# Normalised token-mixing layer with residual, then convolutional gated feed-forward with residual

A Trainium2 kernel in raw Bass, and a series of changes to it. Each change is traced through the code, then its result is given.

The kernel runs a token-mixing layer with RMS normalisation and residual, then a feed-forward layer whose 528 slots in `TABLE` are either "up" products or "down" products. The fp32 operands of the weight products are split by the scalar and vector engines into a high and a low part, and the tensor engine adds three products of the parts in PSUM. Down sums with index d below 183 go to `bank[GROUP + d % GROUP]`; `take_down` on the scalar engine copies each into a `stage` or `stage_end` buffer, and gpsimd adds that buffer into `out_t` by an accumulating DMA. The last two sums, d = 182 and d = 183 (the latter summed in banks 0 and 1), end differently: sync loads the partial output into `part_sum`, the vector engine adds the banks to it, and sync stores `last_out`. Counting semaphores order all of this: `slot_done` for finished slots, `down_out` for copies, `added` and `stage_free` for landed additions.

## The inputs

The reference program's inputs, by name, type and shape:

~~~text
x: float32 [1, 512, 2048]
g_mix: float32 [1, 2048]
w_in: float32 [1, 2048, 11264]
g_q: float32 [1, 128]
g_k: float32 [1, 128]
lb_logits: float32 [2, 1024]
g_hg_out: float32 [1, 128]
p_a: float32 [1, 1024, 2048]
p_b: float32 [1, 1024, 2048]
w_o: float32 [1, 2048, 2048]
g_ffn: float32 [1, 2048]
w_up: float32 [1, 2048, 11264]
conv_w: float32 [1, 3, 11264]
conv_b: float32 [1, 11264]
w_down: float32 [1, 5632, 2048]
~~~

## The kernel

This version passes the check below. Parts that the changes do not touch are left out, as marked.

~~~python
import numpy as np
import concourse.bass as bass
from concourse import mybir
F32 = mybir.dt.float32
F32R = mybir.dt.float32r
I32 = mybir.dt.int32
ALU = mybir.AluOpType
ACT = mybir.ActivationFunctionType
P = 128
SEQ = 512
DM = 2048
KT = DM // P
HEADS = 8
FF = 5632
FT = FF // P
EPS = 1e-6
SCALE = float(P) ** -0.5
MASKED = -(2.0 ** 100)
UK = 8
UC = UK * P
WSLOTS = 4
LEAD = 2
NB = SEQ // P
LEVELS = 7
HEAD_UNITS = 22
HEAD_TILES = 11
HEADS_PER_BODY = 2
# ... lines 28 to 31 left out
GROUP = 4
START2 = UNITS1
START3 = START2 + UNITS2
START4 = START3 + UNITS3
HALF = SEQ // 2
KP = KT // 2
CYCLE = KP + GROUP
RING = 6
SC = 4 * P
WC = 7 * P
GROUPS_F = [[0, 1]] + [list(range(4 * g + 2, 4 * g + 6)) for g in range(10)] + [[FT - 2, FT - 1]]
STAGES, END_STAGES, END = 2, 8, 168
LAST = 2
def feed_forward_slots():
    def whole(c, g):
        nonlocal d
        d += 1
        return (c, d - 1, GROUPS_F[g], True, True)
    slots, d = [], 0
    for f in range(FT):
        slots += [("up", f, kp) for kp in range(KP)]
        if 2 <= f < 6:
            slots += [("down", [whole(c, 0), whole(c + 1, 0)]) for c in range(4 * (f - 2), 4 * (f - 1), 2)]
        elif f >= 6:
            slots += [("down", [whole(c, (f - 2) // 4)]) for c in range((f - 2) % 4 * 4, (f - 2) % 4 * 4 + 4)]
    def pair(c):
        nonlocal d
        d += 2
        return [("down", [(c, d - 2, GROUPS_F[10], True, False)]),
                ("down", [(c, d - 2, GROUPS_F[11], False, True), (c + 1, d - 1, GROUPS_F[11], True, False)]),
                ("down", [(c + 1, d - 1, GROUPS_F[10], False, True)])]
    slots += pair(8)
    slots += [("down", [whole(c, 11), whole(c + 1, 11)]) for c in range(0, 8, 2)]
    return slots + pair(10) + pair(12) + pair(14)
TABLE = feed_forward_slots()
SLOTS = len(TABLE)
LOOP0, BODY, LOOPS = 56, 96, 4
LOOP_END = LOOP0 + LOOPS * BODY
UPS = [sum(t[0] == "up" for t in TABLE[:n]) for n in range(SLOTS + 1)]
START_F = [TABLE.index(("up", f, 0)) for f in range(FT)]
assert SLOTS == 528 and TABLE[LOOP0] == ("up", 6, 0) and TABLE[LOOP_END] == ("up", 38, 0)
DOWNS = sorted((d, c) for t in TABLE if t[0] == "down" for c, d, _, _, last in t[1] if last)
# ... lines 74 to 77 left out
PRODUCTS = [(A11, B11, 0, 0), (S2, T2, 0, 1), (A12, B21, 1, 0), (S4, B22, 1, 1),
# ... lines 79 to 82 left out
ROW = [0, 512, 896, 1152, 1280]
P_MIX, P_FFN, P_CONV = 0, KT, 2 * KT
P_LB0 = P_CONV + 2 * FT * 4
P_LB1 = P_LB0 + HEADS
P_GQ = P_LB1 + HEADS
P_GK, P_GH = P_GQ + 1, P_GQ + 2
NPAR = P_GQ + 3
EXP_LN_SET, SIGMOID_SET = 6, 2
DVE_STEPS1, ACT_STEPS1 = 110, 18
class Steps:
    def __init__(self, eng, sem):
        self.eng, self.sem, self.base, self.n = eng, sem, 0, 0
    def did(self, ins):
        ins.then_inc(self.sem, 1)
        self.n += 1
    def wait(self, back=0):
        self.eng.wait_ge(self.sem, self.base + (self.n - back))
def build_program(nc, x_t, wstream, wslots, params, out_t):
    gates_dram = nc.dram_tensor("gates_scratch", (KT, 2, P, SEQ), F32, kind="Internal").ap()
    base = (nc.sbuf_base + 63) // 64 * 64
    T = SEQ * 4
    def sb(name, cols, at, dt=F32):
        return nc.alloc_sbuf_tensor_at(name, [P, cols], dt, offset=base + at)
# ... lines 106 to 122 left out
    NZ = ROW[4]
# ... lines 124 to 129 left out
    S = sb("S", NB * SEQ, at)
# ... lines 131 to 154 left out
    K = 1024
# ... lines 156 to 159 left out
    VC = 7 * HALF
    kp_at = [R2 + 8 * VC * j for j in range(4)] + [32 * K, R1, R1 + 32 * K, R1 + 14 * K]
    v_hi = [sb(f"v_hi{j}", VC, a, F32R) for j, a in enumerate(kp_at)]
    v_lo = [sb(f"v_lo{j}", VC, a + 4 * VC, F32R) for j, a in enumerate(kp_at)]
    assert 32 * K + 8 * VC + T <= R1 and kp_at[3] + 8 * VC + 4 * T <= R4 and R1 + 64 * K == R2
    vr_at = [R4 - 4 * T, R4 - 2 * T, tile[2]]
    v_raw = [sb(f"v_raw{j}", 2 * SEQ, a) for j, a in enumerate(vr_at)]
    t_raw = sb("t_raw", 4 * HALF, c0)
    assert c0 + 2 * T <= c1
    s_at = [R1 + 28 * K, R1 + 60 * K, R4 - 4 * T, R4 - 2 * T] + [R4 + 2 * T * j for j in range(4)]
    s_hi = [sb(f"s_hi{j}", SEQ, a, F32R) for j, a in enumerate(s_at)]
    s_raw = [sb(f"s_raw{j}", SEQ, a + T) for j, a in enumerate(s_at)]
    s_lo = [sb(f"s_lo{j}", SEQ, a + T, F32R) for j, a in enumerate(s_at)]
    PAD = 2
    a_pad = [sb("a_gate", SEQ + PAD, tile[8]), sb("a_val", SEQ + PAD, tile[8] + T + 32)]
    y_gate, y_val = sb("y_gate", SEQ, tile[10] + 64), sb("y_val", SEQ, tile[11] + 64)
    stage = [sb(f"stage{j}", SEQ, c0 + 64 + T * j) for j in range(STAGES)]
    assert c0 + 64 + STAGES * T <= c1
    stage_end = [sb(f"stage_end{j}", SEQ, R2 + T * j) for j in range(END_STAGES)]
    part_sum = sb("part_sum", LAST * SEQ, R2 + T * END_STAGES)
    last_out = sb("last_out", LAST * SEQ, R2 + T * (END_STAGES + LAST))
    u_sum, v_sum, g_sum = sb("u_sum", HALF, 28 * K), sb("v_sum", HALF, 29 * K), sb("g_sum", SEQ, 30 * K)
    r_tok4 = sb("r_tok4", SEQ, 46 * K)
    c0 = c1
    ones = sb("ones", P, c0)
    c0 += 4 * P
    par = sb("par", NPAR, c0)
    c0 = (c0 + 4 * NPAR + 31) // 32 * 32
    lb = sb("lb", 4 * HEADS, c0)
    c0 += 16 * HEADS
    gq_s = sb("gq_s", 1, c0)
    wait_cell = sb("wait_cell", 1, c0 + 32)
    first_cell = sb("first_cell", 1, c0 + 64)
    c0 += 96
    assert base + c0 <= nc.sbuf_usable_end
    ntri, nones, nmask = (sb(n, P, tile[j]) for j, n in enumerate(("ntri", "nones", "nmask")))
    bank = [nc.alloc_psum_tensor(f"bank{j}", [P, SEQ], F32) for j in range(8)]
    Z = bank[2:6]
    misc_a, misc_b = bank[6], bank[7]
    BANKS2, BANKS3 = [2, 3, 4, 5], [6, 7]
    sem = nc.alloc_semaphore
# ... lines 201 to 228 left out
    h_sq_ready, v_raw_ready, t_step, t_ready, v_hi_ready, v_ready = (
        sem("h_sq_ready"), sem("v_raw_ready"), sem("t_step"), sem("t_ready"), sem("v_hi_ready"), sem("v_ready"))
    w4_in = [sem(f"w4_in{j}") for j in range(RING)]
    w4_step, w4_sums, w4_hi_ready, w4_ready, slot_done = (
        sem("w4_step"), sem("w4_sums"), sem("w4_hi_ready"), sem("w4_ready"), sem("slot_done"))
    p1_ready, up_out, first_out, a_ready, dve4_step = (
        sem("p1_ready"), sem("up_out"), sem("first_out"), sem("a_ready"), sem("dve4_step"))
    pad_ready, conv_start, conv_ready, silu_ready = (
        sem("pad_ready"), sem("conv_start"), sem("conv_ready"), sem("silu_ready"))
    s_raw_ready, s_hi_ready, s_ready = sem("s_raw_ready"), sem("s_hi_ready"), sem("s_ready")
    down_out = sem("down_out")
    added = [sem(f"added{j}") for j in range(STAGES + END_STAGES)]
    stage_free = sem("stage_free")
    part_sum_in, half_done, last_ready, last_stored = (
        sem("part_sum_in"), sem("half_done"), sem("last_ready"), sem("last_stored"))
    act_step, dve_step = sem("act_step"), sem("dve_step")
    def cols(t, j, n=SEQ):
        return t[:, bass.ds(j * n, n)] if not isinstance(j, int) else t[:, j * n:(j + 1) * n]
    def col(t, j):
        return t[:, bass.ds(j, 1)] if not isinstance(j, int) else t[:, j:j + 1]
    def place(n):
        if isinstance(n, int):
            return n, n % RING, n // RING + 1
        i, c = n
        at_ = LOOP0 + c
        return i * BODY + at_, at_ % RING, i * (BODY // RING) + (at_ // RING + 1)
    def entry(n):
        return TABLE[n] if isinstance(n, int) else TABLE[LOOP0 + n[1]]
    def later(n, k):
        return n + k if isinstance(n, int) else (n[0], n[1] + k)
    def is_up(n):
        return entry(n)[0] == "up"
    def exists(n):
        return not isinstance(n, int) or n < SLOTS
    def ups_before(n):
        return UPS[n] if isinstance(n, int) else n[0] * (UPS[LOOP0 + BODY] - UPS[LOOP0]) + UPS[LOOP0 + n[1]]
    def group_of(n, f):
        return f if isinstance(n, int) else n[0] * 8 + f
    def stage_of(d):
        if d < END:
            return stage[d % STAGES], added[d % STAGES], 16 * (d // STAGES + 1)
        j = (d - END) % END_STAGES
        return stage_end[j], added[STAGES + j], 16 * ((d - END) // END_STAGES + 1)
    def down_of(n, d):
        return d if isinstance(n, int) else n[0] * 32 + d
    def diagonal(m):
        a = S[:, 0:1]
        if m == 0:
            return bass.AP(tensor=a.tensor, offset=a.offset, ap=[list(a.ap[0]), [SEQ + P, NB], [1, P]])
        return bass.AP(tensor=a.tensor, offset=a.offset + m,
                       ap=[list(a.ap[0]), [SEQ + P, NB], [2 * m, 64 // m], [1, m]])
    def halves(t, m, c=SEQ):
        return t[:, 0:c].rearrange("p (g two r) -> p g two r", two=2, r=m)
    LEVEL_AT = {0: (0, 0), 1: (0, 256), 2: (1, 0), 3: (1, 256), 4: (0, 0), 5: (0, 256), 6: (1, 0)}
    ROUND = [(0, 1, 2, 3), (4, 5, 6)]
    with nc.Block() as block:
        @block.sync
        def _(sp_):
            def load_unit(n, slot):
                sp_.dma_start(w_raw[slot][:, :], wstream[n, :, :]
                              if isinstance(n, int) else wstream[bass.ds(n, 1), :, :]
                              .rearrange("o p c -> (o p) c")).then_inc(w_in_slot[slot], 16)
            def load_slot(n, ring):
                sp_.dma_start(w4_raw[ring][:, 0:SC], wslots[n, :, :]
                              if isinstance(n, int) else wslots[bass.ds(n, 1), :, :]
                              .rearrange("o p c -> (o p) c")).then_inc(w4_in[ring], 16)
            XC = KT * SEQ // 8
            sp_.dma_start(par[:, :], params).then_inc(par_in, 16)
            load_unit(0, 0)
            for e in range(8):
                sp_.dma_start(x_in[:, e * XC:(e + 1) * XC], x_t[:, e * XC:(e + 1) * XC]).then_inc(x_arrived[e], 16)
                if e == 2:
                    load_unit(1, 1)
            load_unit(2, 2)
            load_unit(3, 3)
            with sp_.Fori(1, START4 // WSLOTS) as r:
                for slot in range(WSLOTS):
                    sp_.wait_ge(unit_done, r * WSLOTS + (slot + 1))
                    load_unit(r * WSLOTS + slot, slot)
            for n in range(RING):
                sp_.wait_ge(unit_done, WSLOTS + START4 - WSLOTS + min(n, WSLOTS - 1) + 1)
                load_slot(n, n)
            with sp_.Fori(0, SLOTS // RING - 1) as r:
                for ring in range(RING):
                    sp_.wait_ge(slot_done, r * RING + (ring + 1))
                    load_slot(r * RING + (RING + ring), ring)
            _, c = DOWNS[-LAST]
            d = max(d for d, c_ in DOWNS[:-LAST] if c_ >= c)
            for e in range(d + 1 - STAGES, d + 1):
                _, done, value = stage_of(e)
                sp_.wait_ge(done, value)
            sp_.wait_ge(slot_done, SLOTS - RING)
            sp_.dma_start(part_sum[:, :], out_t[:, c * SEQ:]).then_inc(part_sum_in, 16)
            sp_.wait_ge(last_ready, 1)
            sp_.dma_start(out_t[:, c * SEQ:(c + 1) * SEQ], last_out[:, 0:SEQ]).then_inc(last_stored, 16)
            for half in range(2):
                at_ = SEQ + HALF * half
                sp_.wait_ge(last_ready, 2 + half)
                sp_.dma_start(out_t[:, c * SEQ + at_:c * SEQ + at_ + HALF],
                              last_out[:, at_:at_ + HALF]).then_inc(last_stored, 16)
            sp_.wait_ge(last_stored, 16 * 3)
        @block.gpsimd
        def _(pool):
            n = 0
            def step(ins):
                nonlocal n
                ins.then_inc(const_step, 1)
                n += 1
                pool.wait_ge(const_step, n)
            step(pool.memset(ones[:, :], 1.0))
            step(pool.memset(nones[:, :], -1.0))
            step(pool.memset(nmask[:, :], MASKED))
            step(pool.affine_select(out=ident[:, :], in_=ones[:, :], compare_op=ALU.is_equal, fill=0.0,
# ... lines 342 to 363 left out
            def load_gates(c, j):
                src = gates_dram[c, :, :, :] if isinstance(c, int) else \
                    gates_dram[bass.ds(c, 1), :, :, :].rearrange("o a p c -> (o a) p c")
                pool.dma_start(g_in[j][:, :].rearrange("p (a c) -> p a c", a=2),
                               src.rearrange("a p c -> p a c")).then_inc(gate_in[j], 16)
# ... lines 369 to 377 left out
            with pool.Fori(0, KT // 2 - 1) as r:
                for j in range(2):
                    pool.wait_ge(tile_out, r * 2 + (2 + TILES3 + j + 1))
                    pool.dma_start(cols(out_t, r * 2 + j), hb[j][:, :]).then_inc(h_stored[j], 16)
                    pool.dma_start(xr[j][:, :], cols(x_t, r * 2 + (j + 2))).then_inc(xr_in[j], 16)
            for j in range(2):
                c = KT - 2 + j
                pool.wait_ge(tile_out, 2 + TILES3 + c + 1)
                pool.dma_start(cols(out_t, c), hb[j][:, :]).then_inc(h_stored[j], 16)
            for j in range(2):
                pool.wait_ge(h_stored[j], 16 * KT // 2)
            pool.sem_inc(stage_free, STAGES)
            seen = 0
            for d, c in DOWNS[:-LAST]:
                buf, done, _ = stage_of(d)
                pool.wait_ge(down_out, GROUP + d + 1)
                pool.dma_start(out_t[:, c * SEQ:(c + 1) * SEQ], buf[:, :], accum_op=ALU.add).then_inc(done, 16)
                while seen < (d if d < END else d - END_STAGES + 2):
                    _, done, value = stage_of(seen)
                    pool.wait_ge(done, value)
                    pool.sem_inc(stage_free, 1)
                    seen += 1
            for d in range(seen, len(DOWNS) - LAST):
                _, done, value = stage_of(d)
                pool.wait_ge(done, value)
        @block.scalar
        def _(act):
            steps = Steps(act, act_step)
            def split_hi(n, slot, arrived):
                act.wait_ge(w_in_slot[slot], arrived)
                act.wait_ge(unit_done, n + 1)
                act.activation(w_hi[slot][:, :], w_raw[slot][:, :], ACT.Copy).then_inc(w_hi_ready, 1)
            def split_ahead(start, i, body, p):
                q = p + LEAD
                if isinstance(i, int):
# ... lines 413 to 421 left out
            XC = KT * SEQ // 4
            def squares(c):
                act.activation(x_sq[:, c * XC:(c + 1) * XC], x_in[:, c * XC:(c + 1) * XC],
                               ACT.Square).then_inc(x_sq_ready, 1)
# ... lines 426 to 441 left out
            def load_tables(table_set):
                act.add_instruction(mybir.InstLoadActFuncSet(name=nc.get_next_instruction_name(),
                                                             act_func_set_id=table_set, engine=act.engine))
            def inv_sqrt_start(ready, value, done):
                act.wait_ge(ready, value)
                steps.did(act.activation(rs[:, :], ms[:, :], ACT.Ln))
                steps.wait()
                act.activation(rs[:, :], rs[:, :], ACT.Exp, scale=-0.5).then_inc(done, 1)
            def squares_of(x, hi):
                steps.did(act.activation(sq[:, :], x, ACT.Square))
                steps.wait()
                act.activation(hi[:, :], sq[:, :], ACT.Copy).then_inc(sq_hi_ready, 1)
            def phase1_body(i):
                for hh in range(HEADS_PER_BODY):
                    def per(a, b):
                        return i * (HEADS_PER_BODY * a) + (hh * a + b)
                    def tile_ready(t):
                        act.wait_ge(tile_out, per(HEAD_TILES, 2 + t + 1))
# ... lines 460 to 535 left out
            YC = GROUP * SEQ
# ... lines 537 to 555 left out
            def tile3(c):
                i = c // 2
                act.wait_ge(tile_out, 2 + TILES3 + c + 1)
                if c % 2 == 0 and i >= 3:
                    act.wait_ge(v_ready, i - 2)
                at_ = SEQ * (1 - c % 2)
                act.activation(v_raw[i % 3][:, at_:at_ + SEQ], hb[c % 2][:, :], ACT.Copy,
                               scale=col(par, P_FFN + c)).then_inc(v_raw_ready, 1)
                act.activation(sq[:, :], hb[c % 2][:, :], ACT.Square).then_inc(h_sq_ready, 1)
            def hi_kp(i):
                act.wait_ge(t_ready, i + 1)
                act.activation(v_hi[i][:, 0:3 * HALF], v_raw[i % 3][:, 0:3 * HALF], ACT.Copy)
                act.activation(v_hi[i][:, 3 * HALF:VC], t_raw[:, :], ACT.Copy).then_inc(v_hi_ready, 1)
            def hi_slot(n):
                if exists(n):
                    at_, ring, loads = place(n)
                    if is_up(n):
                        act.wait_ge(w4_sums, ups_before(n) + 1)
                    else:
                        act.wait_ge(w4_in[ring], loads * 16)
                    width = WC if is_up(n) else SC
                    act.activation(w4_hi[ring][:, 0:width], w4_raw[ring][:, 0:width], ACT.Copy).then_inc(w4_hi_ready, 1)
            for i in range(KP - 1):
                for p in range(4):
# ... lines 580 to 593 left out
            def p1_copy(n, f):
                act.wait_ge(slot_done, place(n)[0] - n_since(n, f))
                if f > 1:
                    act.wait_ge(first_out, 1)
                    act.wait_ge(up_out, group_of(n, f - 1))
                elif f > 0:
                    act.wait_ge(up_out, 1)
                b0 = 4 * (f == 1)
                act.activation(g_sum[:, 0:HALF], bank[b0][:, 0:HALF], ACT.Copy).then_inc(p1_ready, 1)
            def n_since(n, f):
                return (n if isinstance(n, int) else LOOP0 + n[1]) - (START_F[f] + KP)
            def conv_term(n, f, which):
                fn = group_of(n, f)
                act.wait_ge(a_ready, fn * 2 + (which + 1))
                if f > 0:
                    act.wait_ge(s_raw_ready, fn)
                at_ = fn * 4 + (P_CONV + 4 * FT * which)
                act.activation((y_gate, y_val)[which][:, :], a_pad[which][:, PAD:PAD + SEQ], ACT.Identity,
                               scale=col(par, at_ + 2), bias=col(par, at_ + 3)).then_inc(conv_start, 1)
            def silu(n, f):
                act.wait_ge(conv_ready, group_of(n, f + 1))
                act.activation(y_gate[:, :], y_gate[:, :], ACT.Silu).then_inc(silu_ready, 1)
            def s_high(n, f):
                act.wait_ge(s_raw_ready, group_of(n, f + 1))
                act.activation(s_hi[f % 8][:, :], s_raw[f % 8][:, :], ACT.Copy).then_inc(s_hi_ready, 1)
            def take_down(n, d, slots_done):
                act.wait_ge(slot_done, slots_done)
                if d < END:
                    act.wait_ge(stage_free, down_of(n, d + 1))
                elif d >= END + END_STAGES:
                    act.wait_ge(stage_free, STAGES + d - END_STAGES + 1)
                act.activation(stage_of(d)[0][:, :], bank[GROUP + d % GROUP][:, :], ACT.Copy).then_inc(down_out, 1)
            act.sem_inc(down_out, GROUP)
            def position(n):
# ... lines 628 to 669 left out
                if 6 <= f < FT - 1:
                    if q == KP:
                        p1_copy(n, f)
                    if q == KP + 1:
                        take_down(n, d0, slots_done)
                    if q == KP + 2:
                        conv_term(n, f, 0)
                        take_down(n, d0 + 1, slots_done)
                    if q == KP + 3:
                        conv_term(n, f, 1)
                if f == FT - 1:
                    if q == KP:
                        p1_copy(n, f)
                        conv_term(n, f, 0)
                        conv_term(n, f, 1)
                        silu(n, f)
                    if q == KP + 2:
                        s_high(n, f)
                    if KP < q <= CYCLE:
                        take_down(n, d0 + q - KP - 1, slots_done)
                    if q > CYCLE:
                        for c, d, _, _, last in TABLE[n - 1][1]:
                            if last and d < len(DOWNS) - LAST:
                                take_down(n, d, slots_done)
            for n in range(LOOP0):
                position(n)
            with act.Fori(0, LOOPS) as i:
                for c in range(BODY):
                    position((i, c))
            for n in range(LOOP_END, SLOTS):
                position(n)
        @block.vector
        def _(dve):
            steps = Steps(dve, dve_step)
            def split_lo(n, slot):
                dve.wait_ge(w_hi_ready, n + 1)
                dve.tensor_tensor(w_lo[slot][:, :], w_raw[slot][:, :], w_hi[slot][:, :].bitcast(F32),
                                  ALU.subtract).then_inc(w_ready, 1)
            def split_ahead(start, i, body, p):
                q = p + LEAD
                if isinstance(i, int):
                    n = start + i * body + q
                    if WSLOTS < n < START4:
                        split_lo(n, n % WSLOTS)
                else:
                    split_lo(i * body + (start + q), q % WSLOTS)
# ... lines 716 to 718 left out
            steps.did(dve.tensor_tensor(lb[:, 0:HEADS], par[:, P_LB0:P_LB0 + HEADS],
                                        par[:, P_LB1:P_LB1 + HEADS], ALU.max))
            steps.wait()
            for j, at_ in enumerate((P_LB0, P_LB1)):
                dve.tensor_tensor(lb[:, (2 + j) * HEADS:(3 + j) * HEADS], par[:, at_:at_ + HEADS],
                                  lb[:, 0:HEADS], ALU.subtract).then_inc(lb_max, 1)
            XC = KT * SEQ // 4
# ... lines 726 to 751 left out
            steps.wait()
            dve.tensor_tensor(sq[:, :], x_sq[:, 0:SEQ], x_sq[:, SEQ:2 * SEQ], ALU.add).then_inc(sumsq_ready, 1)
            dve.wait_ge(lb_exp, 1)
            steps.did(dve.tensor_tensor(lb[:, 2 * HEADS:3 * HEADS], lb[:, 0:HEADS], lb[:, HEADS:2 * HEADS], ALU.add))
# ... lines 756 to 761 left out
            STEPS0 = steps.n
            def mean_square(psum, width, done):
                dve.tensor_scalar(ms[:, :], psum[:, :], 1.0 / width, EPS, ALU.mult, ALU.add).then_inc(done, 1)
            def newton(st, out):
                st.did(dve.tensor_tensor(tmp[:, :], rs[:, :], rs[:, :], ALU.mult))
                st.wait()
                st.did(dve.tensor_tensor(tmp[:, :], tmp[:, :], ms[:, :], ALU.mult))
                st.wait()
                st.did(dve.tensor_scalar(tmp[:, :], tmp[:, :], -0.5, 1.5, ALU.mult, ALU.add))
                st.wait()
                st.did(dve.tensor_tensor(out, tmp[:, :], rs[:, :], ALU.mult))
                st.wait()
            rms_steps = Steps(dve, rms_step)
            def token_mean(k, psum):
                dve.wait_ge(rms_sum, k)
                mean_square(psum, DM, rms_ms)
            def token_factor(k, out):
                dve.wait_ge(rms_rs, k)
                newton(rms_steps, out)
            def level(L):
                m = 1 << L
                X = halves(xl[:, L * SEQ:(L + 1) * SEQ], m)
                F_, G_ = halves(pre, m), halves(suf, m)
                Q, K = halves(qn, m), halves(kn, m)
# ... lines 786 to 815 left out
            def last_gate(i, hh):
                def before(a):
                    return i * (HEADS_PER_BODY * a) + hh * a
                dve.wait_ge(gate_stored[1], before(32) - 16)
                dve.wait_ge(unit_done, before(HEAD_UNITS) + WSLOTS)
                dve.tensor_tensor(g_out[1][:, :], bank[(hh * HEAD_TILES - 1) % 2][:, :], r_tok[:, :],
                                  ALU.mult).then_inc(tile_out, 1)
            def phase1_body(i):
                for hh in range(HEADS_PER_BODY):
                    def per(a, b):
                        return i * (HEADS_PER_BODY * a) + (hh * a + b)
                    def take(t, out):
                        dve.wait_ge(unit_done, per(HEAD_UNITS, WSLOTS + 2 * t + 2))
                        b = t if late and t < 4 else (hh * HEAD_TILES + t) % 2
                        dve.tensor_tensor(out, bank[b][:, :], r_tok[:, :], ALU.mult).then_inc(tile_out, 1)
                    def normed(k, x, gain):
                        dve.wait_ge(rs_ready, per(3, k))
                        newton(steps, tmp[:, :])
                        return dve.scalar_tensor_tensor(out=x, in0=x, scalar=gain, in1=tmp[:, :],
                                                        op0=ALU.mult, op1=ALU.mult)
                    def squares_lo(k):
                        dve.wait_ge(sq_hi_ready, per(3, k))
                        dve.tensor_tensor(sq_lo[:, :], sq[:, :], sq_hi[k == 3][:, :].bitcast(F32),
                                          ALU.subtract).then_inc(sq_ready, 1)
                    def gate_out(t):
                        j = (t - 7) % 2
                        stores = per(32, 16 * ((t - 7) // 2))
                        if not isinstance(stores, int) or stores:
                            dve.wait_ge(gate_stored[j], stores)
                        take(t, g_out[j][:, :])
# ... lines 846 to 960 left out
            YC = GROUP * SEQ
# ... lines 962 to 969 left out
            with dve.Fori(0, KT // 2) as i:
                for c in range(2):
                    for p in range(2):
# ... lines 973 to 979 left out
                        if p == 1:
                            mr = cols(m_raw, i * 2 + c)
                            dve.wait_ge(tile_out, i * 4 + (2 + TILES2 + 2 * c + 2))
                            dve.tensor_tensor(mr, tmp[:, :], og[:, :], ALU.add).then_inc(m_raw_ready, 1)
                            dve.wait_ge(m_hi_ready, i * 2 + (c + 1))
                            dve.wait_ge(m_raw_ready, i * 2 + (c + 1))
# ... lines 986 to 990 left out
            def tile3(c):
# ... lines 992 to 994 left out
                if i > 0:
                    dve.wait_ge(h_stored[j], 16 * i)
                dve.wait_ge(unit_done, WSLOTS + done)
                dve.tensor_tensor(hb[j][:, :], bank[BANKS3[j]][:, :], xr[j][:, :], ALU.add).then_inc(tile_out, 1)
                dve.wait_ge(h_sq_ready, c + 1)
                steps.wait()
                steps.did(dve.tensor_tensor(og[:, :], og[:, :], sq[:, :], ALU.add))
            def part(t, j, n=1):
                return t[:, j * HALF:(j + n) * HALF]
# ... lines 1004 to 1014 left out
            def lo_kp(i):
                dve.wait_ge(v_hi_ready, i + 1)
                dve.tensor_tensor(part(v_lo[i], 0, 3), part(v_raw[i % 3], 0, 3), part(v_hi[i], 0, 3).bitcast(F32),
                                  ALU.subtract)
                dve.tensor_tensor(part(v_lo[i], 3, 4), t_raw[:, :], part(v_hi[i], 3, 4).bitcast(F32),
                                  ALU.subtract).then_inc(v_ready, 1)
            def blocks(t, j, n=1):
                return t[:, j * P:(j + n) * P]
            def sums(n):
# ... lines 1024 to 1027 left out
                w = w4_raw[ring]
                dve.wait_ge(w4_in[ring], loads * 16)
                dve.tensor_tensor(blocks(w, S1, 2).rearrange("p (a c) -> p a c", a=2),
                                  blocks(w, 0).unsqueeze(1).broadcast_to((P, 2, P)),
                                  blocks(w, A22, 2).rearrange("p (a c) -> p a c", a=2),
                                  ALU.add).then_inc(w4_step, 1)
                dve.wait_ge(w4_step, u * 2 + 1)
                dve.tensor_tensor(blocks(w, S2), blocks(w, S1), blocks(w, A11), ALU.add).then_inc(w4_step, 1)
                dve.wait_ge(w4_step, u * 2 + 2)
                dve.tensor_tensor(blocks(w, S4), blocks(w, A12), blocks(w, S2), ALU.add).then_inc(w4_sums, 1)
            def lo_slot(n):
                if exists(n):
                    at_, ring, loads = place(n)
                    width = WC if is_up(n) else SC
                    dve.wait_ge(w4_hi_ready, at_ + 1)
                    dve.tensor_tensor(w4_lo[ring][:, 0:width], w4_raw[ring][:, 0:width],
                                      w4_hi[ring][:, 0:width].bitcast(F32), ALU.subtract).then_inc(w4_ready, 1)
            for i in range(KP - 1):
                for p in range(4):
# ... lines 1047 to 1075 left out
            def take_up(n, f):
                fn = group_of(n, f)
                b0 = 4 * (f == 1)
                dve.wait_ge(dve4_step, fn * DVE_STEPS4 + 2)
                dve.tensor_tensor(a_pad[1][:, PAD:PAD + SEQ].rearrange("p (a c) -> p a c", a=2),
                                  v_sum[:, :].unsqueeze(1).broadcast_to((P, 2, HALF)),
                                  bank[b0 + 2][:, :].rearrange("p (a c) -> p a c", a=2), ALU.add).then_inc(dve4_step, 1)
                dve.wait_ge(dve4_step, fn * DVE_STEPS4 + 3)
                dve.tensor_tensor(a_pad[0][:, PAD:PAD + SEQ], bank[b0 + 1][:, :], g_sum[:, :],
                                  ALU.add).then_inc(first_out if f == 1 else up_out, 1)
            def normalise(n, f):
                fn = group_of(n, f)
                if f == 1:
                    dve.wait_ge(first_out, 1)
                else:
                    dve.wait_ge(up_out, group_of(n, max(f, 1)))
                dve.tensor_tensor(a_pad[0][:, PAD:PAD + SEQ], a_pad[0][:, PAD:PAD + SEQ], r_tok4[:, :],
                                  ALU.mult).then_inc(a_ready, 1)
# ... lines 1094 to 1112 left out
            def product(n, f):
                fn = group_of(n, f)
                dve.wait_ge(silu_ready, fn + 1)
                dve.wait_ge(dve4_step, fn * DVE_STEPS4 + 7)
                dve.tensor_tensor(s_raw[f % 8][:, :], y_gate[:, :], y_val[:, :],
                                  ALU.mult).then_inc(s_raw_ready, 1)
            def s_low(n, f):
                k = f % 8
                dve.wait_ge(s_hi_ready, group_of(n, f + 1))
                dve.tensor_tensor(s_lo[k][:, :], s_raw[k][:, :], s_hi[k][:, :].bitcast(F32),
                                  ALU.subtract).then_inc(s_ready, 1)
# ... lines 1124 to 1195 left out
                        conv_tap(n, f, 1, 1)
                        conv_tap(n, f, 1, 0)
                        product(n, f)
                    if q == KP + 3:
                        s_low(n, f)
            for n in range(LOOP0):
                position(n)
            with dve.Fori(0, LOOPS) as i:
                for c in range(BODY):
                    position((i, c))
            for n in range(LOOP_END, SLOTS):
                position(n)
            dve.wait_ge(part_sum_in, 16)
            dve.wait_ge(slot_done, SLOTS - 1)
            dve.tensor_tensor(last_out[:, 0:SEQ], bank[GROUP + DOWNS[-2][0] % GROUP][:, :], part_sum[:, 0:SEQ],
                              ALU.add).then_inc(last_ready, 1)
            for half in range(2):
                at_ = HALF * half
                if half == 0:
                    dve.wait_ge(half_done, 1)
                else:
                    dve.wait_ge(slot_done, SLOTS)
                dve.tensor_tensor(last_out[:, SEQ + at_:SEQ + at_ + HALF],
                                  bank[half][:, 0:HALF],
                                  part_sum[:, SEQ + at_:SEQ + at_ + HALF], ALU.add).then_inc(last_ready, 1)
        @block.tensor
        def _(pe):
            pe.sem_inc(unit_done, WSLOTS)
            def three(out, slot, kk, hi, lo, first, last):
                wh = w_hi[slot][:, kk * P:(kk + 1) * P]
                wl = w_lo[slot][:, kk * P:(kk + 1) * P]
                nc.tensor.matmul(out, wh, hi, start=first, stop=False)
                nc.tensor.matmul(out, wh, lo, start=False, stop=False)
                return nc.tensor.matmul(out, wl, hi, start=False, stop=last)
            def unit(n, slot, b, hi, lo, k0, first, last, ready=None, step=None, halfway=None):
                pe.wait_ge(w_ready, n + 1)
                for kk in range(UK):
                    if ready is not None and kk % step == 0:
                        pe.wait_ge(ready, (k0 + kk) // step + 1)
                    ins = three(bank[b][:, :], slot, kk, cols(hi, k0 + kk), cols(lo, k0 + kk),
                                first and kk == 0, last and kk == UK - 1)
                    if halfway is not None and kk == UK // 2 - 1:
                        halfway()
                ins.then_inc(unit_done, 1)
            def sum_squares(out, x):
                return nc.tensor.matmul(out[:, :], ones[:, :], x, start=True, stop=True)
            def sum_split_squares(hi):
                nc.tensor.matmul(misc_a[:, :], ones_r[:, :], hi[:, :], start=True, stop=False)
                return nc.tensor.matmul(misc_a[:, :], ones_r[:, :], sq_lo[:, :], start=False, stop=True)
            def to_tokens():
                for b in range(NB):
                    ins = nc.tensor.transpose(misc_b[:, b * P:(b + 1) * P], v_in[:, b * P:(b + 1) * P], ident[:, :])
                ins.then_inc(vt_done, 1)
            def mix(out):
                for b in range(NB):
                    ins = nc.tensor.matmul(out[:, b * P:SEQ], v_tok[:, b * P:(b + 1) * P],
                                           S[:, b * SEQ + b * P:(b + 1) * SEQ], start=b == 0, stop=b == NB - 1,
                                           skip_group_check=True)
                ins.then_inc(mix_done, 1)
# ... lines 1255 to 1264 left out
            def sum_x():
                pe.wait_ge(const_step, 1)
                pe.wait_ge(sumsq_ready, 1)
                sum_squares(misc_b, sq[:, :]).then_inc(rms_sum, 1)
            def phase1_body(i):
                for hh in range(HEADS_PER_BODY):
                    def per(a, b):
                        return i * (HEADS_PER_BODY * a) + (hh * a + b)
# ... lines 1273 to 1335 left out
            with pe.Fori(0, KT // 2) as i:
                for c in range(2):
                    for br in range(2):
                        p = 2 * c + br
                        pe.wait_ge(tile_out, i * 4 + (TILES2 + p - 1))
                        unit(i * 4 + (START2 + p), p, BANKS2[p], y_hi, y_lo, UK * br, True, True, y_ready, GROUP)
            def unit3(i, p, c, half):
                if half == 0:
                    pe.wait_ge(tile_out, i * 2 + (TILES3 + c + 1))
                pe.wait_ge(m_ready, UK * (half + 1))
                unit(i * 4 + (START3 + p), p, BANKS3[c], m_hi, m_lo, UK * half, half == 0, half == 1)
            with pe.Fori(0, KP - 1) as i:
# ... lines 1348 to 1351 left out
            def up_slot(n):
                _, f, kp = entry(n)
                at_, ring, loads = place(n)
                if f == 0:
                    pe.wait_ge(v_ready, kp + 1)
                if f == 1 and kp == 0:
                    pe.wait_ge(rms_ms, 2)
                if f > 1 and kp == 0:
                    pe.wait_ge(up_out, group_of(n, f - 1))
                pe.wait_ge(w4_ready, at_ + 1)
                for w, x, b, half in PRODUCTS:
                    out = bank[4 * (f == 1) + b][:, half * HALF:(half + 1) * HALF]
                    wh, wl = (t[ring][:, w * P:(w + 1) * P] for t in (w4_hi, w4_lo))
                    xh, xl_ = (t[kp][:, x * HALF:(x + 1) * HALF] for t in (v_hi, v_lo))
                    nc.tensor.matmul(out, wh, xh, start=kp == 0 and half == 0, stop=False, skip_group_check=True)
                    nc.tensor.matmul(out, wh, xl_, start=False, stop=False, skip_group_check=True)
                    ins = nc.tensor.matmul(out, wl, xh, start=False, stop=kp == KP - 1, skip_group_check=True)
                ins.then_inc(slot_done, 1)
            def in_halves(ring, at_, fs, first):
                for half in range(2):
                    here = slice(HALF * half, HALF * (half + 1))
                    out = bank[half][:, 0:HALF]
                    for kk, f in enumerate(fs, at_):
                        wh, wl = (t[ring][:, kk * P:(kk + 1) * P] for t in (w4_hi, w4_lo))
                        sh, sl = s_hi[f % 8][:, here], s_lo[f % 8][:, here]
                        nc.tensor.matmul(out, wh, sh, start=first and f == fs[0], stop=False)
                        nc.tensor.matmul(out, wh, sl, start=False, stop=False)
                        ins = nc.tensor.matmul(out, wl, sh, start=False, stop=not first and f == fs[-1])
                    if half == 0 and not first:
                        ins.then_inc(half_done, 1)
                return ins
            def down_slot(n):
                at_, ring, loads = place(n)
                kk = 0
                pe.wait_ge(first_out, 1)
                pe.wait_ge(w4_ready, at_ + 1)
                for c, d, fs, first, last in entry(n)[1]:
                    pe.wait_ge(s_ready, group_of(n, fs[-1] + 1))
                    pe.wait_ge(down_out, down_of(n, d + 1))
                    if d == DOWNS[-1][0]:
                        ins = in_halves(ring, kk, fs, first)
                        continue
                    out = bank[GROUP + d % GROUP][:, :]
                    for f in fs:
                        wh, wl = (t[ring][:, kk * P:(kk + 1) * P] for t in (w4_hi, w4_lo))
                        sh, sl = s_hi[f % 8][:, :], s_lo[f % 8][:, :]
                        nc.tensor.matmul(out, wh, sh, start=first and f == fs[0], stop=False)
                        nc.tensor.matmul(out, wh, sl, start=False, stop=False)
                        ins = nc.tensor.matmul(out, wl, sh, start=False, stop=last and f == fs[-1])
                        kk += 1
                ins.then_inc(slot_done, 1)
            def slot4(n):
                if is_up(n):
                    up_slot(n)
                else:
                    down_slot(n)
                if isinstance(n, int) and n == 3:
                    pe.wait_ge(tile_out, 2 + TILES3 + KT)
                    pe.wait_ge(sumsq_ready, 2)
                    sum_squares(bank[7], tmp[:, :]).then_inc(rms_sum, 1)
            for n in range(LOOP0):
                slot4(n)
            with pe.Fori(0, LOOPS) as i:
                for c in range(BODY):
                    slot4((i, c))
            for n in range(LOOP_END, SLOTS):
                slot4(n)
def column_tiles(w):
    k, n = w.shape
    return w.reshape(k // UC, UK, P, n // P, P).transpose(3, 0, 2, 1, 4).reshape(n // P, k // UC, P, UC)
def weight_stream(w_in, p_a, p_b, w_o):
    s = np.empty((START4, P, UC), np.float32)
    wi = column_tiles(w_in)
    H = HEADS
# ... lines 1426 to 1447 left out
def channels(a):
    return a.reshape(-1, P).T
def kernel(x, g_mix, w_in, g_q, g_k, lb_logits, g_hg_out, p_a, p_b, w_o, g_ffn, w_up, conv_w, conv_b, w_down):
# ... lines 1451 to 1466 left out
    args = [nc.dram_tensor(n, a.shape, F32, kind="ExternalInput").ap() for n, a in arrays.items()]
    out = nc.dram_tensor("out_t", (P, KT * SEQ), F32, kind="ExternalOutput").ap()
# ... lines 1469 to 1472 left out
~~~

## The check

Each version is built for the chip and then run in the instruction-level simulator with its race detector on. The run must end, and the outputs must be finite and agree with the reference within bounds. A version can fail by a data race (a PSUM bank conflict among them), a semaphore race, a deadlock, NaN or inf, wrong values, a read of memory that it has not written, or a refusal by the build. The simulator fills memory that was never written with NaN and refuses most reads of bytes that still belong to an earlier tile.

## Change 1, to the kernel above

~~~diff
--- before.py
+++ after.py
@@ -41,7 +41,6 @@
 WC = 7 * P
 GROUPS_F = [[0, 1]] + [list(range(4 * g + 2, 4 * g + 6)) for g in range(10)] + [[FT - 2, FT - 1]]
 STAGES, END_STAGES, END = 2, 8, 168
-LAST = 2
 def feed_forward_slots():
     def whole(c, g):
         nonlocal d
@@ -176,8 +175,6 @@
     stage = [sb(f"stage{j}", SEQ, c0 + 64 + T * j) for j in range(STAGES)]
     assert c0 + 64 + STAGES * T <= c1
     stage_end = [sb(f"stage_end{j}", SEQ, R2 + T * j) for j in range(END_STAGES)]
-    part_sum = sb("part_sum", LAST * SEQ, R2 + T * END_STAGES)
-    last_out = sb("last_out", LAST * SEQ, R2 + T * (END_STAGES + LAST))
     u_sum, v_sum, g_sum = sb("u_sum", HALF, 28 * K), sb("v_sum", HALF, 29 * K), sb("g_sum", SEQ, 30 * K)
     r_tok4 = sb("r_tok4", SEQ, 46 * K)
     c0 = c1
@@ -312,21 +309,6 @@
                 for ring in range(RING):
                     sp_.wait_ge(slot_done, r * RING + (ring + 1))
                     load_slot(r * RING + (RING + ring), ring)
-            _, c = DOWNS[-LAST]
-            d = max(d for d, c_ in DOWNS[:-LAST] if c_ >= c)
-            for e in range(d + 1 - STAGES, d + 1):
-                _, done, value = stage_of(e)
-                sp_.wait_ge(done, value)
-            sp_.wait_ge(slot_done, SLOTS - RING)
-            sp_.dma_start(part_sum[:, :], out_t[:, c * SEQ:]).then_inc(part_sum_in, 16)
-            sp_.wait_ge(last_ready, 1)
-            sp_.dma_start(out_t[:, c * SEQ:(c + 1) * SEQ], last_out[:, 0:SEQ]).then_inc(last_stored, 16)
-            for half in range(2):
-                at_ = SEQ + HALF * half
-                sp_.wait_ge(last_ready, 2 + half)
-                sp_.dma_start(out_t[:, c * SEQ + at_:c * SEQ + at_ + HALF],
-                              last_out[:, at_:at_ + HALF]).then_inc(last_stored, 16)
-            sp_.wait_ge(last_stored, 16 * 3)
         @block.gpsimd
         def _(pool):
             n = 0
@@ -388,7 +370,7 @@
                 pool.wait_ge(h_stored[j], 16 * KT // 2)
             pool.sem_inc(stage_free, STAGES)
             seen = 0
-            for d, c in DOWNS[:-LAST]:
+            for d, c in DOWNS:
                 buf, done, _ = stage_of(d)
                 pool.wait_ge(down_out, GROUP + d + 1)
                 pool.dma_start(out_t[:, c * SEQ:(c + 1) * SEQ], buf[:, :], accum_op=ALU.add).then_inc(done, 16)
@@ -397,7 +379,7 @@
                     pool.wait_ge(done, value)
                     pool.sem_inc(stage_free, 1)
                     seen += 1
-            for d in range(seen, len(DOWNS) - LAST):
+            for d in range(seen, len(DOWNS)):
                 _, done, value = stage_of(d)
                 pool.wait_ge(done, value)
         @block.scalar
@@ -689,7 +671,7 @@
                         take_down(n, d0 + q - KP - 1, slots_done)
                     if q > CYCLE:
                         for c, d, _, _, last in TABLE[n - 1][1]:
-                            if last and d < len(DOWNS) - LAST:
+                            if last:
                                 take_down(n, d, slots_done)
             for n in range(LOOP0):
                 position(n)
@@ -698,6 +680,7 @@
                     position((i, c))
             for n in range(LOOP_END, SLOTS):
                 position(n)
+            take_down(SLOTS, len(DOWNS) - 1, SLOTS)
         @block.vector
         def _(dve):
             steps = Steps(dve, dve_step)
@@ -1205,19 +1188,6 @@
                     position((i, c))
             for n in range(LOOP_END, SLOTS):
                 position(n)
-            dve.wait_ge(part_sum_in, 16)
-            dve.wait_ge(slot_done, SLOTS - 1)
-            dve.tensor_tensor(last_out[:, 0:SEQ], bank[GROUP + DOWNS[-2][0] % GROUP][:, :], part_sum[:, 0:SEQ],
-                              ALU.add).then_inc(last_ready, 1)
-            for half in range(2):
-                at_ = HALF * half
-                if half == 0:
-                    dve.wait_ge(half_done, 1)
-                else:
-                    dve.wait_ge(slot_done, SLOTS)
-                dve.tensor_tensor(last_out[:, SEQ + at_:SEQ + at_ + HALF],
-                                  bank[half][:, 0:HALF],
-                                  part_sum[:, SEQ + at_:SEQ + at_ + HALF], ALU.add).then_inc(last_ready, 1)
         @block.tensor
         def _(pe):
             pe.sem_inc(unit_done, WSLOTS)
@@ -1367,19 +1337,6 @@
                     nc.tensor.matmul(out, wh, xl_, start=False, stop=False, skip_group_check=True)
                     ins = nc.tensor.matmul(out, wl, xh, start=False, stop=kp == KP - 1, skip_group_check=True)
                 ins.then_inc(slot_done, 1)
-            def in_halves(ring, at_, fs, first):
-                for half in range(2):
-                    here = slice(HALF * half, HALF * (half + 1))
-                    out = bank[half][:, 0:HALF]
-                    for kk, f in enumerate(fs, at_):
-                        wh, wl = (t[ring][:, kk * P:(kk + 1) * P] for t in (w4_hi, w4_lo))
-                        sh, sl = s_hi[f % 8][:, here], s_lo[f % 8][:, here]
-                        nc.tensor.matmul(out, wh, sh, start=first and f == fs[0], stop=False)
-                        nc.tensor.matmul(out, wh, sl, start=False, stop=False)
-                        ins = nc.tensor.matmul(out, wl, sh, start=False, stop=not first and f == fs[-1])
-                    if half == 0 and not first:
-                        ins.then_inc(half_done, 1)
-                return ins
             def down_slot(n):
                 at_, ring, loads = place(n)
                 kk = 0
@@ -1388,9 +1345,6 @@
                 for c, d, fs, first, last in entry(n)[1]:
                     pe.wait_ge(s_ready, group_of(n, fs[-1] + 1))
                     pe.wait_ge(down_out, down_of(n, d + 1))
-                    if d == DOWNS[-1][0]:
-                        ins = in_halves(ring, kk, fs, first)
-                        continue
                     out = bank[GROUP + d % GROUP][:, :]
                     for f in fs:
                         wh, wl = (t[ring][:, kk * P:(kk + 1) * P] for t in (w4_hi, w4_lo))
~~~

The change removes the separate ending for the last two entries of DOWNS, with part_sum, last_out and in_halves, and sends them through take_down and the accumulating DMA. Two things are to be checked: whether act runs take_down exactly once per entry of DOWNS, after its final slot, and whether stage_free and added order every reuse of stage_end and every accumulation into the same columns of out_t.

`pair(14)` ends `TABLE`: slot 526 closes d = 182 and opens d = 183, and slot 527 closes d = 183. Without the bound, position n = 527 passes d = 182 from `TABLE[526]` to `take_down`, through the call that serves 168 to 181, and like them one position after the closing slot. `TABLE[527]` is no position's `TABLE[n - 1]`, so d = 183 comes only from the added call, behind `slot_done` 528. Its matmuls now all go to bank 7 and end with slot 527. The copies number 184, and with the initial `GROUP` `down_out` reaches the 188 that gpsimd needs.

d = 182 waits for `stage_free` 177 and refills `stage_end[6]`, last used by d = 174; d = 183 waits for 178 and refills `stage_end[7]`, last used by d = 175. From d = 174 on, gpsimd has seen d - 6 additions land after issuing d. With the initial 2, it reaches 177 at d = 181 and 178 at d = 182, so both buffers are free. Column tiles 14 and 15 of `out_t` were last accumulated by d = 158 and 159, both landed, and the closing loop waits for 177 to 183.

Verdict: it passes the check.

Result: the version passed the check.

## Change 2, to the kernel above

~~~diff
--- before.py
+++ after.py
@@ -698,6 +698,7 @@
                     position((i, c))
             for n in range(LOOP_END, SLOTS):
                 position(n)
+            take_down(SLOTS, len(DOWNS) - 1, SLOTS)
         @block.vector
         def _(dve):
             steps = Steps(dve, dve_step)
~~~

The change adds a call of take_down for the last entry of DOWNS at the end of the scalar engine's program. Two things are to be checked: whether the bank that take_down reads is complete and its stage_end buffer unused by others at that point, and whether gpsimd raises stage_free to the value that this call waits for.

`down_slot` sends d = `DOWNS[-1][0]` = 183 to `in_halves`, which writes `bank[0]` and `bank[1]`. The added call reads `bank[GROUP + 183 % GROUP]`, bank 7, whose last sums are those of d = 179, closed in slot 521. The copy would therefore take a stale sum into `stage_end[7]`, last used by d = 175. That is a fault of its own, but the `activation` stands behind two waits. The first, `slot_done` 528, is met when the tensor engine finishes its slots.

The second is `STAGES + d - END_STAGES + 1` = 2 + 183 - 8 + 1 = 178 on `stage_free`. gpsimd adds `STAGES` = 2 once, then 1 per `seen`. Its loop covers `DOWNS[:-LAST]`, d = 0 to 181, and at d = 181 the bound is 181 - 8 + 2 = 175, so `stage_free` stops at 177. The closing loop over d = 175 to 181 only waits on `added` and has no `sem_inc`. No other printed line raises `stage_free`. The scalar engine waits for 178 forever at this call, before the stale bank is read, and the run cannot end.

Verdict: it deadlocks.

Result: the version deadlocked.

~~~text
DeadlockException: Deadlock detected!
simulate(): machine quiescent with 6 timeline(s) still parked — deadlock:
  The program has branches, so an instruction said to be still to come may never run.
  Core 0: ACT is stuck at I-3906 (Activation, kernel.py:625): stage_free (Sem206) is 177 and must be >= 178. Everything found on this core that adds to it has run; PL I-1229 (EventSemaphore, just after kernel.py:394) is the last in program order.
  Core 0: PL is stuck at I-17087 (EventSemaphore): barrier_Pool_Activation_PE_DVE_SP_gather (Sem96) is 3 and must be >= 4. ACT I-17078 (Drain, just after kernel.py:625) would add 1, but comes 2 instructions after I-3906, where ACT is stuck.
[cut]
~~~

## Change 3, to the kernel above

~~~diff
--- before.py
+++ after.py
@@ -1216,7 +1216,7 @@
                 else:
                     dve.wait_ge(slot_done, SLOTS)
                 dve.tensor_tensor(last_out[:, SEQ + at_:SEQ + at_ + HALF],
-                                  bank[half][:, 0:HALF],
+                                  bank[GROUP + DOWNS[-1][0] % GROUP][:, at_:at_ + HALF],
                                   part_sum[:, SEQ + at_:SEQ + at_ + HALF], ALU.add).then_inc(last_ready, 1)
         @block.tensor
         def _(pe):
~~~

The change makes the two final additions on the vector engine read bank[GROUP + DOWNS[-1][0] % GROUP] at columns at_ onward in place of bank[half]. Two things are to be checked: whether the tensor engine leaves the sums for DOWNS[-1] in the bank and columns now read, and whether half_done and slot_done order the last writes of those columns before each read.

`down_slot` tests `if d == DOWNS[-1][0]` for each part and, for d = 183, calls `in_halves` and continues. There `out = bank[half][:, 0:HALF]`, so tokens 0 to 255 of the sum for d = 183 lie in bank 0 and tokens 256 to 511 in bank 1. The bank now read is 4 + 183 % 4 = 7. Its last writer is d = 179, column tile 11, opened in slot 520 and closed in slot 521; d = 182 uses bank 6. Bank 7 thus holds the sums of tile 11.

`half_done` rises after the first half of slot 527 and `slot_done` 528 after the second, both behind slot 521, since matmuls complete in program order. The scalar engine's copy of d = 179 is also over: before `in_halves` the tensor engine waits for `down_out` 184, which is 4 plus 180 copies. The reads are ordered, but of the wrong data. The additions put tile 11's sums onto the `part_sum` of tile 15, and sync stores that into the last 128 channels of every token.

Verdict: it gives wrong values.

Result: the version gave wrong values.

~~~text
output 0 (1, 512, 2048): relative error 1.267e-01 (under 2e-2 is asked for); farthest at (0, 211, 2018): 411.47564697265625 for 89.31949615478516
~~~
